# A change to a kernel

A Trainium2 kernel in raw Bass. Each change is traced through the code before it is run; then its result is given, and at the end why.

## The inputs

From the reference program:

~~~python
D_MODEL = 1024
BATCH = 1
SEQ = 256
DEPTH = 2
HEAD_DIM = 64
RET_HEADS = 4
RET_DK = 64
RET_DV = 128
DIL_HEADS = 4
SB_HEADS = 4
MIX_WIDTH = RET_HEADS * RET_DV + DIL_HEADS * HEAD_DIM + SB_HEADS * HEAD_DIM
IN_SIZES = (RET_HEADS * RET_DK, RET_HEADS * RET_DK, RET_HEADS * RET_DV, RET_HEADS * RET_DV,
            DIL_HEADS * HEAD_DIM, DIL_HEADS * HEAD_DIM, DIL_HEADS * HEAD_DIM,
            SB_HEADS * HEAD_DIM, SB_HEADS * HEAD_DIM, SB_HEADS * HEAD_DIM)
IN_WIDTH = sum(IN_SIZES)
D_FF = 2816
BLOCK = 128
RET_CHUNK = 128
WINDOWS = (128, 512, 2048)
DILATIONS = (1, 4, 16)
ROPE_THETA = 10000.0
ALPHA = (2.0 * DEPTH) ** 0.25
BETA = (8.0 * DEPTH) ** -0.25
LN_EPS = 1e-5
GN_EPS = 1e-6
FFN_RES = 0.5
N_MOD = 9
GRID_W = 64
CTX_LEN = 256
N_Q_HEADS = 8
N_KV_HEADS = 2
ATTN_WIDTH = N_Q_HEADS * HEAD_DIM
KV_WIDTH = N_KV_HEADS * HEAD_DIM
Q_BLOCK = 128
POOL_WINDOWS = (2, 4, 8, 16)
N_POOL_GROUPS = 4
POOL_GROUP_DIM = 128
CONV_WIDTH = D_MODEL
CONV_K = 3
def setup_inputs(seed=0):
    out = dict(first_inputs(seed))
    for name, value in second_inputs(seed + 1).items():
        if name != "x":
            out[name + "_2"] = value
    return out
def setup_inputs(seed=0):
    import zlib
    import numpy as np
    out = dict(_drawn_inputs(seed))
    spreads = {}
    factors = {'b_ada': 5.326,
     'ctx_2': 8.0,
     'c_ctx_2': 5.193,
     'b_mod_2': 8.0,
     'q_norm_g_2': 8.0,
     'k_norm_g_2': 8.0,
     'pool_scale_2': 8.0}
    for name, (base, spread) in spreads.items():
        noise = np.random.default_rng([zlib.crc32(name.encode()), seed]).standard_normal(out[name].shape)
        drawn = base * np.exp(spread * noise) if base else spread * noise
        out[name] = __import__('jax').numpy.asarray(drawn.astype(out[name].dtype))
    for name, factor in factors.items():
        out[name] = (out[name] * factor).astype(out[name].dtype)
    return out
~~~

## The kernel

This version passes the check below. Parts that the changes do not touch are left out, as marked.

~~~python
from contextlib import ExitStack
import numpy as np
import concourse.bass as bass
from concourse import mybir
F32 = mybir.dt.float32
R32 = mybir.dt.float32r
ALU = mybir.AluOpType
ACT = mybir.ActivationFunctionType
AX_X = mybir.AxisListType.X
P = 128
S = 256
TT = S // P
D = 1024
KC = D // P
FF = 2816
TILES = FF // P
STEP = 2 * P
PAIRS = (TILES - 2) // 4
# ... lines 19 to 24 left out
QH = 8
EXPERTS = 16
CAP = 2 * S // EXPERTS
NEG = -1.0e30
ALPHA = (2.0 * LAYERS) ** 0.25
LN_EPS, GN_EPS, NORM_EPS = 1e-5, 1e-6, 1e-6
RQ, RK, RV, RG, DQ, DK, DV, SQ, SK, SV = 0, 256, 512, 1024, 1536, 1792, 2048, 2304, 2560, 2816
RET, DIL, STB = 0, 1, 2
QCOL, KCOL, VCOL, VW = (RQ, DQ, SQ), (RK, DK, SK), (RV, DV, SV), (RDV, HD, HD)
MOD2 = 9 * LAYERS
CTX_ROW = MOD2 + 6 * LAYERS
JOBS = CTX_ROW + 2
FIRST_JOBS = 2
JOBS_LAYER = 3 * PAIRS
assert FIRST_JOBS + LAYERS * JOBS_LAYER == JOBS
MIX_IN_USES = IN_W * D // (P * 2048)
MIX_USES = MIX_IN_USES + D * D // (P * 2048)
MIX_S = tuple(6 + u % 6 for u in range(MIX_IN_USES)) + (0, 1, 2, 6)
MIX_GROUPS = (3, 4, 5, 0, 1, 2)
# ... lines 44 to 50 stand in the diff
SPARE = 7
FEW = 2 * CAP
FEW_BANKS = (0, 1, 2, 3, 5, 6, 7, 0)
UT_TURNS = [0, 1, 3, 4, 5, 7, 9, 10, 11, 12]
ATT = [(DIL, 0), (STB, 0), (DIL, 1), (STB, 1), (RET, 0), (RET, 1)]
class Steps:
    def __init__(self, sem, names):
        self.s, self.names, self.next = sem, list(names), 0
    def at(self, name, inst=0):
        return inst * len(self.names) + self.names.index(name) + 1
    def sig(self, name):
        assert self.names[self.next] == name, (self.names[self.next], name)
        self.next = (self.next + 1) % len(self.names)
        return self.s
def stack_constants():
    i = np.arange(P, dtype=np.float64)
    t = np.arange(S, dtype=np.float32)
    out = {}
    out["ident"] = np.eye(P, dtype=np.float32)
    out["ones"] = np.ones((P, P), np.float32)
# ... lines 71 to 102 left out
    for g, w in enumerate((2, 4, 8, 16)):
# ... lines 104 to 109 left out
CONSTS = ("ident", "ones", "later", "strict", "decay", "windows", "closed", "rope1")
MIXER_ONLY = ("later", "strict", "decay", "windows", "closed", "rope1")
CONSTS2 = ("pool", "w_grp", "rope2", "qk_gain", "p_scale", "w_router", "conv_w", "slot_no")
def build(nc, A, out):
    with ExitStack() as ctx:
        def sb(name, shape):
            return ctx.enter_context(nc.sbuf_tensor(name, shape, F32))
# ... lines 117 to 124 left out
        with nc.sbuf_tensor("below_parts", [P, 8, 2048], F32):
            with nc.sbuf_tensor("parts", [P, 19968], R32) as parts:
# ... lines 127 to 129 left out
        W = sb("W", [P, SLOTS, 2048])
        tmp = sb("tmp", [P, TT, D])
        scr = sb("scr", [P, SCR])
        W_mod = sb("W_mod", [P, 2, 2048])
        qm = sb("qm", [P, 12, S])
        x_tok = sb("x_tok", [P, TT, D])
        uT = sb("uT", [P, KC, S])
        y_tok = tmp
        first_mod = [W_mod[:, 0, :], W_mod[:, 1, :]] + [W[:, s, :] for s in (6, 7, 3, 4, 5)] + [W_mod[:, 0, :]]
        gate_att = sb("gate_att", [P, 2, D])
        gate_row, att_0 = gate_att[:, 0, :], gate_att[:, 1, :]
        gain_row = sb("gain_row", [P, D])
        mod_acc = sb("mod_acc", [P, D])
        mod_bias = sb("mod_bias", [P, 256])
        mod_out = sb("mod_out", [P, 256])
        first_row = [mod_out, mod_acc[:, 0:256]]
        cond = sb("cond", [P, JOBS, KC])
        cond_now = sb("cond_now", [P, KC, 32])
        mix_bias = [mod_bias, cond_now[:, :, :].rearrange("p k n -> p (k n)")]
        mix_acc = [mod_acc, att_0, mod_acc, mod_acc, mod_acc]
        cvec = sb("cvec_sb", [P, 2, 3, KC])
        ctx_mod = cvec[:, 0, 0:2, :]
        shift_c = sb("shift_c", [P, KC])
        scale_c = sb("scale_c", [P, KC])
        u_scale = sb("u_scale", [P, KC])
# ... lines 155 to 161 stand in the diff
        neg_max = sb("neg_max", [P, 2, 4])
        den = sb("den", [P, 16])
        key_max = sb("key_max", [P, 16])
        K = {n: sb("k_" + n, list(A[n].shape)) for n in CONSTS if n not in MIXER_ONLY}
        k_mixer = sb("k_mixer", [P, 2048])
        at = 0
        for n in MIXER_ONLY:
            size = int(np.prod(A[n].shape[1:]))
            K[n] = k_mixer[:, at:at + size]
            at += size
        assert at == 2048
        K["decay"] = K["decay"].rearrange("p (h s) -> p h s", h=NH)
        K["rope1"] = K["rope1"].rearrange("p (n t k) -> p n t k", n=4, t=TT)
        psum = ctx.enter_context(nc.psum_tensor("psum", [P, 8, 512], F32))
        def part(of, at, *shape):
            n = int(np.prod(shape))
            v = of[:, at:at + n]
            names = "abcd"[:len(shape)]
            if len(shape) > 1:
# ... lines 181 to 189 left out
        d_hi = part(parts, 8192, 2, D)
        d_lo = part(parts, 10240, 2, D)
        u_hi = part(parts, 12288, KC, S)
        u_lo = part(parts, 14336, KC, S)
        h_hi = part(parts, 16384, 2, S)
        h_lo = part(parts, 16896, 2, S)
# ... lines 196 to 275 left out
        pe_down = sem("pe_down")
# ... lines 277 to 284 left out
        acc_t0 = sem("first_token_tile_summed")
# ... lines 286 to 299 left out
        m_pe = steps("mixer_pe", "p30 p31 p40 p41 p50 qk2 p51 qk3 p00 qk4 qk5 A0 p01 A1 B0 p10 C0 A2 B1 p11 C1 A3 B2 p20 C2 "
                     "qk0 qk1 B3 A4 C3 A5 p21 C4 C5 out".split())
        m_act = steps("mixer_act", "ev30 ev31 ev40 ev41 ev50 qk2 ev51 ev00 qk4 exp0 ev01 ln1 PT0 ev10 exp2 a1 ev11 PT2 ln3 "
                      "ev20 qk0 a3 ev21 silu_g gn_sqrt".split())
        m_dve = steps("mixer_dve", "rot1 qk3 qk5 max0 p0 na1 rot0 lk1 max2 s1 y0 am1 p2 y1 na3 lk3 y2 qk1 s3 r4 am3 r5 y3 "
                      "gn_var y".split())
        m2_pe = steps("mix2_pe", "c0 c1 p00 p01 p10 p11 p02 p12 kT q pool0 pool1 S0 S1 grp0 grp1 T0 S2".split()
# ... lines 307 to 309 left out
        m2_act = steps("mix2_act", "c0 c1 p00 p01 p10 p11 rms p02 p12 kT q e0 e1 grp0 grp1 PT0".split()
# ... lines 311 to 327 left out
        FFN_TILES = 2 * LAYERS * TILES
        MIXIN_S, MIXOUT_S = (7, 0, 6, 1, 2), (3, 4, 5, 8)
        STEPS = 2 * PAIRS + 1
        LAYER_FILLS = [STEPS + 1] * 3 + [STEPS] * 3 + [3] + [2] * 5
        fills = [LAYERS * n for n in LAYER_FILLS]
        before = {}
# ... lines 334 to 347 left out
        def _(sp):
# ... lines 349 to 380 left out
            def step_weights(l, k, parity, j, used, between=lambda: None):
# ... lines 382 to 388 left out
                between()
# ... lines 390 to 393 left out
            def ffn_stream(l, k):
                base = 1 + l * (2 * TILES) + k * TILES
# ... lines 396 to 398 left out
                if k == 1:
                    for c in (2, 3):
                        mod_chunk(l * JOBS_LAYER + (FIRST_JOBS + 2 * PAIRS - 1), c, PAIRS - 1)
                    sp.wait_ge(m_pe.s, m_pe.at("out", l))
                with sp.Fori(0, PAIRS) as i:
                    for r in range(2):
                        def chunk(c):
                            mod_chunk(l * JOBS_LAYER + i + (FIRST_JOBS + 2 * PAIRS * k), c)
                        step_weights(l, k, r + 1, i * 2 + (r + 1), base + i * 4 + 2 * r, lambda: chunk(2 * r))
                        chunk(2 * r + 1)
            for l in range(LAYERS):
                ffn_stream(l, 0)
                def mix_chunks(first, end):
                    for n in range(first, end):
                        mod_chunk(l * JOBS_LAYER + (FIRST_JOBS + PAIRS + n // 4), n % 4, n // 4)
                for u in range(MIX_USES):
# ... lines 415 to 419 left out
                    elif u < 6:
                        sp.wait_ge(pe_down, l * (2 * TILES) + (1 + TILES))
                    elif s >= 6:
                        last = u - 6 if u < MIX_IN_USES else s
                        sp.wait_ge(m_pe.s, m_pe.at(f"p{MIX_GROUPS[last // 2]}1", l))
# ... lines 425 to 446 left out
            for g in range(4):
                if g == 3:
                    sp.wait_ge(pe_down, 1 + FFN_TILES)
                rows_of(A["w_mix_out"], MIXOUT_S[g], g)
            def spread_block(layer, b, to, done):
                for n, w in enumerate((A["w_exp_gate"], A["w_exp_up"])):
                    sp.dma_start(to[:, 4 * n:4 * n + 4, :], w[layer, 1, P * b:P * b + P, :].rearrange("p (q n) -> p q n", n=256)
                                 ).then_inc(done, 16)
            def gate_up_block(layer, e, b, to, done):
                for n, w in enumerate((A["w_exp_gate"], A["w_exp_up"])):
# ... lines 457 to 482 left out
            def expert_stream(layer):
# ... lines 484 to 494 left out
                with sp.Fori(3, EXPERTS) as e:
# ... lines 496 to 503 left out
            first_slots(0, [(s, (pe_down, 1 + FFN_TILES)) for s in (9, 10, 11)])
# ... lines 505 to 530 left out
        def _(pool):
            pool.memset(mod_bias[:, :], 0.0).then_inc(zeroed, 1)
            pool.dma_start(cvec[:, 0, :, :], A["cvec"]).then_inc(s_cvec, 16)
            def columns(s, row, need=None):
# ... lines 535 to 539 left out
                for n, dst in enumerate((shift_c, scale_c)):
# ... lines 541 to 569 left out
            for name in CONSTS:
                if name not in MIXER_ONLY:
                    pool.dma_start(K[name][:], A[name]).then_inc(s_const, 16)
# ... lines 573 to 575 left out
            for l in range(LAYERS):
                for k in range(3):
# ... lines 578 to 582 left out
                    if s == 0:
                        for name in MIXER_ONLY:
                            pool.dma_start(K[name], A[name]).then_inc(s_mixer_const, 16)
# ... lines 586 to 612 left out
        def _(pe):
            ident = K["ident"]
            def keep_running(bank, n):
                for _ in range(n):
                    pe.matmul(psum[:, bank, 0:256], ident[:, :], K["ones"][:, :].unsqueeze(1).to_broadcast([P, 2, P]),
                              start=True, stop=True, skip_group_check=True)
            def mod_quarter(job, done, c, bank=6, first=None):
# ... lines 620 to 628 left out
                for kk in range(2):
                    for q in range(4):
                        ins = pe.matmul(psum[32 * q:32 * q + 32, bank, 0:256], cond_now[:, 2 * c + kk, :],
                                        part(w, 0, 2, D)[:, kk, 256 * q:256 * q + 256],
                                        start=(c == 0 and kk == 0), stop=(c == 3 and kk == 1), skip_group_check=True)
                ins.then_inc(mod_freed[c % 2], 1)
            def mod_sum(job, bank=6, acc=mod_acc):
                pe.wait_ge(mod_freed[1], job * 2 + 2)
                pe.wait_ge(mod_taken, job)
                for q in range(4):
                    ins = pe.matmul(psum[32 * q:32 * q + 32, bank, 0:256], K["ones"][:, 0:32], acc[:, 256 * q:256 * q + 256],
                                    start=True, stop=True, skip_group_check=True)
# ... lines 641 to 657 left out
            def turn_tiles(first, waits=None):
                for t in range(TT):
                    if waits:
                        keep_running(0 if t else 7, waits[t])
                    turn_tile(first + t, t)
                if waits:
                    keep_running(0, waits[2])
            def turned_first(inst, kc):
                if kc % 2 == 0:
                    pe.wait_ge(tr_first, 4 * UT_TURNS.index(inst) + kc // 2 + 1)
            def turned(inst):
                if inst in UT_TURNS:
                    pe.wait_ge(tr_first, 4 * UT_TURNS.index(inst) + 4)
                pe.wait_ge(tr_act, inst + 2)
                pe.wait_ge(tr_dve, inst + 2)
            def ffn(l, k):
                f0 = 1 + l * (2 * TILES) + k * TILES
                def gate_up(t, i=0):
                    pe.wait_ge(lo_gu, f0 + i * 4 + (t + 1))
                    if t >= 2:
                        pe.wait_ge(dve_h, f0 + i * 4 + (t - 1))
                    for g in range(2):
                        for n, (w, u) in enumerate(((gu_hi, u_hi), (gu_lo, u_hi), (gu_hi, u_lo))):
                            if t == 0 and g == 0 and n == 2:
                                pe.wait_ge(u_low, l * 2 + (k + 1))
                            for kc in range(KC):
                                ins = pe.matmul(psum[:, 4 + t % 2, S * g:S * g + S], w[:, t % 2, g, kc, :],
# ... lines 685 to 712 stand in the diff
                    w = part(W[:, at[kc // 2], :], 0, 2, D)
                    for h in halves:
                        ins = pe.matmul(psum[:, 2 * t + h, :], src(kc)[:, P * t:P * t + P], w[:, kc % 2, 512 * h:512 * h + 512],
                                        start=(kc == order[0]), stop=(kc == order[-1]), skip_group_check=True)
                return ins
            def mixer(l):
                if l == 0:
                    pe.wait_ge(s_mixer_const, 16 * len(MIXER_ONLY))
                def slot(u):
                    s = MIX_S[u]
                    n = STEPS // 2 + 2 if s < 3 else MIX_S[:u + 1].count(s)
                    pe.wait_ge(landed[s], (l * LAYER_FILLS[s] + n) * 16)
                    return s
                def project(g, t, bank):
                    for kc in range(KC):
                        u = 2 * MIX_GROUPS.index(g) + kc // 4
                        s = slot(u) if kc % 4 == 0 else MIX_S[u]
                        ins = pe.matmul(psum[:, bank, :], uT[:, kc, P * t:P * t + P],
                                        part(W[:, s, :], 0, 4, 512)[:, kc % 4, :], start=(kc == 0), stop=(kc == KC - 1))
                    ins.then_inc(m_pe.sig(f"p{g}{t}"), 1)
                def row_sum(n):
                    mod_sum(l * JOBS_LAYER + (FIRST_JOBS + PAIRS + n), MIX_BANK[n], mix_acc[n])
                def heads_turned(g, bank):
                    kind, hb = g // 2, g % 2
                    for n, col in enumerate((QCOL[kind], KCOL[kind])):
# ... lines 738 to 753 left out
                def second(b):
# ... lines 755 to 761 left out
                    else:
                        pe.wait_ge(m_dve.s, m_dve.at(f"lk{b}", l))
                        for hh in range(2):
                            lk = stb_z[:, hh, :]
                            pe.matmul(bk[:, hh, 0:3 * P], K["later"][:, :], lk, start=True, stop=False, skip_group_check=True)
                            ins = pe.matmul(bk[:, hh, P:S], K["ones"][:, :], lk[:, S:3 * P], start=False, stop=True,
                                            skip_group_check=True)
# ... lines 769 to 823 left out
                pe.wait_ge(mod_taken, l * JOBS_LAYER + (FIRST_JOBS + 2 * PAIRS - 2))
# ... lines 825 to 862 left out
                pe.wait_ge(mod_taken, l * JOBS_LAYER + (FIRST_JOBS + 2 * PAIRS - 1))
# ... lines 864 to 871 left out
                times_rows(y_now, at, 0, (0, 1, 2, 3), order).then_inc(acc_t0, 1)
# ... lines 873 to 875 left out
            for job in range(FIRST_JOBS):
                for c in range(4):
                    if 4 * job + c == 6:
                        pe.wait_ge(s_const, 16 * (len(CONSTS) - len(MIXER_ONLY)))
                        turn_tiles(1)
# ... lines 881 to 891 left out
            for l in range(LAYERS):
                if l:
                    turn_tiles(6 * l + 1, (16, 0, 5))
                turned(l * 4)
                ffn(l, 0)
                turn_tiles(6 * l + 3, (12, 0, 3))
                turned(l * 4 + 1)
                mixer(l)
                turn_tiles(6 * l + 5, (1, 6, 5))
# ... lines 901 to 915 left out
            for t, b in ((0, 0), (0, 1), (1, 0), (1, 1), (0, 2), (1, 2)):
                if t == 0 and b < 2:
                    pe.wait_ge(m2_act.s, m2_act.at(f"c{b}"))
                for n, g in enumerate(((0, 1), (2,), (3, 4))[b]):
# ... lines 920 to 926 left out
            for n, src in enumerate((ctx_kv[:, 0, 0:P], ctx_kv[:, 1, 0:P], proj2[:, 0, 512:640], proj2[:, 1, 512:640])):
# ... lines 928 to 962 left out
            for n in range(16):
# ... lines 964 to 968 left out
                for c, v in enumerate((ctx_kv[:, 0, kv:kv + HD], ctx_kv[:, 1, kv:kv + HD],
# ... lines 970 to 989 left out
            times_rows(lambda kc: uT[:, kc, :], at, 0, (0, 1, 2, 3), order).then_inc(acc_t0, 1)
            times_rows(lambda kc: uT[:, kc, :], at, 1, (0, 1, 2, 3), order, (0,)).then_inc(acc_half, 1)
            times_rows(lambda kc: uT[:, kc, :], at, 1, (0, 1, 2, 3), order, (1,)).then_inc(m2_pe.sig("out"), 1)
            def experts(layer):
# ... lines 994 to 1034 left out
                def gate_up(e, first=False, extra=False):
# ... lines 1036 to 1040 left out
                    for b in range(KC):
# ... lines 1042 to 1055 left out
                        for q in range(4):
                            ins = pe.matmul(psum[32 * q:32 * q + 32, 4, :].rearrange("p (g n) -> p g n", g=2),
                                            xeT[:, b, 0:CAP] if first else xe_now[:, b, :], w[:, :, q, :],
                                            start=(b == 0), stop=(b == KC - 1),
                                            skip_group_check=True)
# ... lines 1061 to 1077 left out
                def down(e, first=False):
                    pe.wait_ge(e_act.s, e_act.at("hT", e + EXPERTS * layer))
                    for c in range(KC):
                        s = KC + c // 2
                        if c % 2 == 0:
                            if not first and c == 6:
                                keep_running(5, 1)
                            pe.wait_ge(landed[s], expert_landed(layer, s, e, first))
                        for q in range(4):
                            ins = pe.matmul(psum[32 * q:32 * q + 32, 6, 0:256], e_hT[:, c % 2, 32 * (c // 2):32 * (c // 2) + 32],
                                            part(W[:, s, :], 0, 2, D)[:, c % 2, 256 * q:256 * q + 256],
                                            start=(c == 0), stop=(c == KC - 1), skip_group_check=True)
                        if c % 2:
                            ins.then_inc(e_pe.sig(f"d{c // 2}"), 1)
                def added(e, first=False):
# ... lines 1093 to 1099 left out
                    for tt in range(TT):
                        for h in range(2):
                            ins = pe.matmul(psum[:, 2 * tt + h, :], GT[:, P * tt:P * tt + P], R[:, 512 * h:512 * h + 512],
                                            start=first, stop=True, skip_group_check=True)
                        ins.then_inc(e_out, 1)
                def expert_end(e):
                    gates_turned()
                    hidden_turned(e)
                    down(e)
# ... lines 1109 to 1113 left out
                down(0, first=True)
# ... lines 1115 to 1120 left out
                with pe.Fori(2, EXPERTS) as e:
# ... lines 1122 to 1124 left out
            turn_tiles(17, (13, 0, 5))
            turned(11)
            for fb in range(KC):
                if fb >= 2:
                    pe.wait_ge(cv_dve.s, cv_dve.at(f"f{fb - 2}"))
                for n, p in ([(n, p) for p in range(3) for n in range(3)] if fb == 0 else
# ... lines 1131 to 1141 left out
                    for kc in range(KC):
                        ins = pe.matmul(o, w[:, kc, :], u[:, kc, :], start=(n != 1 and p == 0 and kc == 0),
                                        stop=(p == 2 and kc == KC - 1), skip_group_check=True)
# ... lines 1145 to 1152 left out
            times_rows(conv_out, at, 0, (6, 7), range(KC)).then_inc(acc_t0, 1)
# ... lines 1154 to 1157 left out
        def _(act):
# ... lines 1159 to 1163 left out
            def turn_tiles(inst, s, split=False):
                act.wait_ge(tr_pe, inst * 4 + 3)
                for kc in range(KC // 2):
                    src = psum[:, 6, P * kc:P * kc + P]
                    ins = act.activation(uT[:, kc, P:S], src, copy, bias=u_shift[:, kc:kc + 1], scale=u_scale[:, kc:kc + 1])
                    if kc == 1 and inst in ROUTER_TURNS:
                        ins.then_inc(routed_act, 1)
                if split:
                    act.drain()
                    ins = act.activation(u_hi[:, 0:4, :], uT[:, 0:4, :], copy)
                ins.then_inc(tr_act, 1)
            def turn_first(inst, s):
                act.wait_ge(cols_ready, s + 1)
                for kc in range(KC // 2 if inst in SHARED_TURNS else KC):
                    if kc % 4 == 0:
                        act.wait_ge(tr_pe, inst * 4 + kc // 4 + 1)
                    src = psum[:, 4 + kc // 4, P * (kc % 4):P * (kc % 4) + P]
                    ins = act.activation(uT[:, kc, 0:P], src, copy, bias=u_shift[:, kc:kc + 1], scale=u_scale[:, kc:kc + 1])
                    if kc % 2:
                        ins.then_inc(tr_first, 1)
            def root(s, t):
                act.wait_ge(pn_var, 2 * s + t + 1)
                if s in SQUARED or (s in HALVED and t == 0):
                    var = stats[:, 2 * t + 1, 0:1]
                    act.activation(psum[:, 2 * t:2 * t + 2, :], part(tmp[:, t, :], 0, 2, 512), ACT.Square, bias=stats[:, 2 * t, 1:2],
                                   scale=1.0 / 32, accum_out=var)
                    act.drain()
# ... lines 1191 to 1196 stand in the diff
                    root(s - 1, 1)
                turn_first(inst, s)
                if s - 1 not in SQUARED:
                    root(s - 1, 1)
                turn_tiles(inst, s, split)
            def weights(l, k, t, i=0):
                q = (t // 2 + k) % 2
                fill0 = l * LAYER_FILLS[3 * q] + (0, (PAIRS + 2, PAIRS)[q])[k]
                return 3 * q, (fill0 + i + (t // 4 + 1)) * 16
            def high_gate_up(l, k, t, i=0):
                f0 = 1 + l * (2 * TILES) + k * TILES
                b, n = weights(l, k, t, i)
                if t % 2 == 0:
                    act.wait_ge(landed[b], n)
                    act.wait_ge(landed[b + 1], n)
                act.wait_ge(pe_gu, f0 + i * 4 + (t - 1) if t else max(f0 - 1, 1))
                for g in range(2):
                    ins = act.activation(gu_hi[:, t % 2, g, :, :],
                                         part(W[:, b + g, :], 0, KC, STEP)[:, :, P * (t % 2):P * (t % 2) + P], copy)
                ins.then_inc(hi_gu, 1)
            def ffn(l, k, then=None):
                f0 = 1 + l * (2 * TILES) + k * TILES
                def high_down(t, i=0):
# ... lines 1220 to 1222 left out
                    act.wait_ge(pe_down, f0 + i * 4 + (t - 1) if t else f0)
                    act.activation(d_hi[:, t % 2, :], part(W[:, b + 2, :], 0, 2, D)[:, t % 2, :], copy
                                   ).then_inc(hi_d, 1)
                def silu(t, i=0):
                    act.wait_ge(pe_gu, f0 + i * 4 + (t + 1))
                    if t >= 1:
                        act.wait_ge(dve_h, f0 + i * 4 + (t - 1))
                    act.activation(silu_g[:, t % 2, :], psum[:, 4 + t % 2, 0:S], ACT.Silu).then_inc(act_silu, 1)
                high_down(0)
                silu(0)
                with act.Fori(0, PAIRS) as i:
                    for t in range(1, 5):
                        high_gate_up(l, k, t + 1, i)
                        high_down(t, i)
                        silu(t, i)
                        if t == 4:
                            mod_row(l * JOBS_LAYER + i + (FIRST_JOBS + 2 * PAIRS * k))
                high_down(TILES - 1)
                if then is not None:
                    high_gate_up(*then, 0)
# ... lines 1243 to 1248 stand in the diff
                def evacuate(g, t, bank):
                    act.wait_ge(m_pe.s, m_pe.at(f"p{g}{t}", l))
                    act.activation(proj[:, t, 512 * g:512 * g + 512], psum[:, bank, :], copy).then_inc(m_act.sig(f"ev{g}{t}"), 1)
                def row_out(n):
                    mod_row(l * JOBS_LAYER + (FIRST_JOBS + PAIRS + n))
                def heads(g, bank):
                    kind, hb = g // 2, g % 2
                    bk = psum[:, bank, :]
                    act.wait_ge(m_pe.s, m_pe.at(f"qk{g}", l))
                    for hh in range(2):
                        rows_ = slice(64 * hh, 64 * hh + 64)
                        act.activation(qm[rows_, NH * kind + 2 * hb + hh, :], bk[rows_, 0:S], copy)
                    act.activation(kT[:, 2 * kind + hb, :], bk[:, S:2 * S], copy).then_inc(m_act.sig(f"qk{g}"), 1)
                def exps(b):
                    act.wait_ge(m_dve.s, m_dve.at(f"max{b}", l))
                    for hh in range(2):
                        for t in range(TT):
                            blk = att[b % 2][:, hh, 0:P] if t == 0 else att[b % 2][:, hh, P:3 * P]
                            ins = act.activation(blk, blk, ACT.Exp, bias=neg_max[:, b // 2, 2 * hh + t:2 * hh + t + 1])
                    ins.then_inc(m_act.sig(f"exp{b}"), 1)
                def logs(b):
# ... lines 1270 to 1272 left out
                    act.activation(stb_l, stb_l, ACT.Ln, bias=K["ones"][:, 0:1]).then_inc(m_act.sig(f"ln{b}"), 1)
# ... lines 1274 to 1315 left out
                act.activation(rstd[:, :], rstd[:, :], ACT.Sqrt).then_inc(m_act.sig("gn_sqrt"), 1)
# ... lines 1317 to 1323 left out
            for l in range(LAYERS):
                if l == 0:
                    turn_first(0, 0)
                    turn_tiles(0, 0, split=True)
                    high_gate_up(0, 0, 1)
                else:
                    norm_turn(3, 4, split=True)
# ... lines 1331 to 1335 left out
                norm_turn(3 * l + 2, 4 * l + 3, split=True)
                mod_row(l * JOBS_LAYER + (FIRST_JOBS + 2 * PAIRS - 1))
                ffn(l, 1, (1, 0) if l == 0 else None)
            act.wait_ge(ctx_cols, 32)
            act.activation(ctx_mod[:, 1, :], ctx_mod[:, 1, :], copy, bias=K["ones"][:, 0:1])
# ... lines 1341 to 1352 left out
            turn_tiles(9, 6)
# ... lines 1354 to 1364 left out
            act.activation(stats[:, 0:4, :], stats[:, 0:4, :], ACT.Sqrt).then_inc(m2_act.sig("rms"), 1)
# ... lines 1366 to 1394 left out
            def experts(layer):
# ... lines 1396 to 1410 left out
                                   scale=u_scale[:, kc:kc + 1]).then_inc(r_act.sig(f"s{kc}"), 1)
                def hidden_out(E):
                    act.wait_ge(e_pe.s, e_pe.at("hT", E))
                    act.activation(e_hT[:, :, :], part(psum[:, 5, :], 0, 4, P)[:, 0:2, :], copy).then_inc(e_act.sig("hT"), 1)
                def rows_out(E):
                    act.wait_ge(e_pe.s, e_pe.at("d3", E))
                    for q in range(2):
                        ins = act.activation(R[32 * q:32 * q + 32, 256 * q:256 * q + 256], psum[32 * q:32 * q + 32, 6, 0:256], copy)
                    ins.then_inc(e_act.sig("R"), 1)
                silu(EXPERTS * layer)
                hidden_out(EXPERTS * layer)
                rows_out(EXPERTS * layer)
                silu(EXPERTS * layer + 1)
                for kc in (0, 2, 4, 6):
                    rest_out(kc)
                hidden_out(EXPERTS * layer + 1)
                rows_out(EXPERTS * layer + 1)
                with act.Fori(2, EXPERTS) as e:
                    E = e + EXPERTS * layer
# ... lines 1430 to 1435 stand in the diff
                at = 3 * fb + n
                if fb % 2 == 0:
                    s = 3 * (fb // 2) + n
                    act.wait_ge(landed[s], slot_landed("cin", s))
                if at == 3:
                    act.wait_ge(pn_x, 18)
                if at >= 5:
                    act.wait_ge(cv_pe.s, cv_pe.at(f"f{(at - 5) // 3}a" if (at - 5) % 3 == 0 else f"f{(at - 5) // 3}"))
                act.activation(conv_hi[at % 5], conv_weight(fb, n), copy).then_inc(conv_high, 1)
            for n in range(3):
                conv_rounded(0, n)
            norm_turn(8, 11, split=True)
            for fb in range(KC):
                if fb < KC - 1:
                    for n in range(3):
                        conv_rounded(fb + 1, n)
                act.wait_ge(cv_pe.s, cv_pe.at(f"f{fb}"))
                if fb >= 2:
                    act.wait_ge(cv_dve.s, cv_dve.at(f"f{fb - 2}"))
# ... lines 1455 to 1462 left out
        def _(dve):
# ... lines 1464 to 1482 left out
                if bias is mod_bias:
                    dve.wait_ge(bias_landed, job * 16 + (16 - 16 * odd))
                else:
                    dve.wait_ge(odd_bias, 16 * odd)
                if row is None:
                    dve.wait_ge(mod_stored, job * 16)
                    row = mod_out
                dve.tensor_tensor(row[:, :], psum[:, bank, 0:256], bias[:, :], add).then_inc(mod_taken, 1)
            def columns(s, evacuated=None):
                dve.wait_ge(*((cols_landed, s * 64) if s else (pe_cols, 1)))
                if evacuated is not None:
                    dve.wait_ge(*evacuated)
                if s:
                    dve.scalar_tensor_tensor(u_scale[:, :], scale_c[:, :], 1.0, gain_c[:, :], add, mul)
                    dve.scalar_tensor_tensor(u_shift[:, :], scale_c[:, :], 1.0, bias_c[:, :], add, mul)
                    dve.drain()
                    dve.tensor_tensor(u_shift[:, :], u_shift[:, :], shift_c[:, :], add).then_inc(cols_ready, 1)
                else:
# ... lines 1501 to 1507 stand in the diff
                        ins = dve.tensor_scalar(uT[:, kc, 0:P], psum[:, 5, P * (kc % 4):P * (kc % 4) + P],
                                                u_scale[:, kc:kc + 1], u_shift[:, kc:kc + 1], mul, add)
                        if kc % 2:
                            ins.then_inc(tr_first, 1)
                dve.wait_ge(tr_pe, inst * 4 + 4)
                for kc in range(KC // 2, KC):
                    src = psum[:, 7, P * (kc % 4):P * (kc % 4) + P]
                    ins = dve.tensor_scalar(uT[:, kc, P:S], src, u_scale[:, kc:kc + 1], u_shift[:, kc:kc + 1], mul, add)
# ... lines 1516 to 1522 stand in the diff
                ins.then_inc(tr_dve, 1)
                if split:
                    dve.drain()
                    for h in (1, 0):
                        if h == 0:
                            dve.wait_ge(tr_act, inst + 2)
                        ks = slice(4 * h, 4 * h + 4)
                        ins = dve.tensor_tensor(u_lo[:, ks, :], uT[:, ks, :], u_hi[:, ks, :].bitcast(F32), sub)
                    ins.then_inc(u_low, 1)
            def times_gain(s):
                dve.wait_ge(gain_landed, s * 16)
                for t in range(TT):
                    ins = dve.tensor_tensor(x_tok[:, t, :], x_tok[:, t, :], gain_row[:, :], mul)
                ins.then_inc(x_gained, 1)
            def plus_bias(s):
                dve.wait_ge(lnb_landed, s * 16)
                for t in range(TT):
                    ins = dve.tensor_tensor(x_tok[:, t, :], x_tok[:, t, :], gain_row[:, :], add)
                ins.then_inc(x_biased, 1)
            def norm(s, summed, alpha, res, eps, last=False):
# ... lines 1543 to 1546 left out
                if last:
# ... lines 1548 to 1561 left out
                def moments(t):
# ... lines 1563 to 1565 left out
                    dve.tensor_scalar(inv[:, t:t + 1], mv[:, t, 1:2], eps, None, add).then_inc(pn_var, 1)
# ... lines 1567 to 1572 left out
                def scaled(t):
                    dve.wait_ge(pn_sqrt, 2 * s + t + 1)
                    dve.reciprocal(inv[:, t:t + 1], rstd[:, t:t + 1])
                    dve.drain()
                    if last:
                        dve.scalar_tensor_tensor(tmp[:, t, :], tmp[:, t, :], mv[:, t, 0:1], gain_row[:, :], sub, mul)
                        dve.drain()
                        dve.scalar_tensor_tensor(x_tok[:, t, :], tmp[:, t, :], inv[:, t:t + 1], bias_late[:, :], mul, add
                                                 ).then_inc(pn_x, 1)
                    else:
                        dve.tensor_scalar(x_tok[:, t, :], tmp[:, t, :], mv[:, t, 0:1], inv[:, t:t + 1], sub, mul).then_inc(pn_x, 1)
# ... lines 1584 to 1605 left out
            def low_gate_up(l, k, t, i=0):
                f0 = 1 + l * (2 * TILES) + k * TILES
                b = 3 * ((t // 2 + k) % 2)
                dve.wait_ge(hi_gu, f0 + i * 4 + (t + 1))
                dve.wait_ge(pe_gu, f0 + i * 4 + (t - 1) if t else max(f0 - 1, 1))
                for g in range(2):
                    ins = dve.tensor_tensor(gu_lo[:, t % 2, g, :, :],
                                            part(W[:, b + g, :], 0, KC, STEP)[:, :, P * (t % 2):P * (t % 2) + P],
                                            gu_hi[:, t % 2, g, :, :].bitcast(F32), sub)
                ins.then_inc(lo_gu, 1)
            def ffn(l, k, then=None):
                f0 = 1 + l * (2 * TILES) + k * TILES
                s = 3 * l + 2 * k
                def low_down(t, i=0):
                    b = 3 * ((t // 2 + k) % 2)
                    dve.wait_ge(hi_d, f0 + i * 4 + (t + 1))
                    dve.wait_ge(pe_down, f0 + i * 4 + (t - 1) if t else f0)
                    dve.tensor_tensor(d_lo[:, t % 2, :], part(W[:, b + 2, :], 0, 2, D)[:, t % 2, :],
                                      d_hi[:, t % 2, :].bitcast(F32), sub).then_inc(lo_d, 1)
                def hidden(t, i=0):
                    dve.wait_ge(act_silu, f0 + i * 4 + (t + 1))
                    if t >= 1:
                        dve.wait_ge(pe_down, f0 + i * 4 + (t - 1))
                    h_, hi, lo = h_now[:, t % 2, :], h_hi[:, t % 2, :], h_lo[:, t % 2, :]
                    dve.tensor_tensor(h_, silu_g[:, t % 2, :], psum[:, 4 + t % 2, S:2 * S], mul)
                    dve.drain()
                    dve.tensor_copy(hi, h_)
                    dve.drain()
                    dve.tensor_tensor(lo, h_, hi.bitcast(F32), sub).then_inc(dve_h, 1)
# ... lines 1635 to 1638 left out
                with dve.Fori(0, PAIRS) as i:
                    for t in range(1, 5):
                        low_gate_up(l, k, t + 1, i)
                        low_down(t, i)
                        hidden(t, i)
                        job = l * JOBS_LAYER + i + (FIRST_JOBS + 2 * PAIRS * k)
                        done = l * JOBS_LAYER + i + 2 * PAIRS * k
# ... lines 1646 to 1649 left out
                low_down(TILES - 1)
                if s:
                    plus_bias(s)
                if then is not None:
                    low_gate_up(*then, 0)
                hidden(TILES - 1)
                if then is not None:
                    low_gate_up(*then, 1)
            def rotate(l, kind, table):
                for t in range(TT):
# ... lines 1660 to 1663 left out
                    c_, s_ = (K["rope1"][:, 2 * table + n, t, :] for n in range(2))
# ... lines 1665 to 1672 left out
            def mixer_row(l, n):
                job = l * JOBS_LAYER + (FIRST_JOBS + PAIRS + n)
                mod_row(job, (pe_mod, job - FIRST_JOBS + 2), MIX_BANK[n], None, mix_bias[n % 2], 2 * l + (n + 1) // 2)
            def mixer(l):
                if l == 0:
                    dve.wait_ge(s_mixer_const, 16 * len(MIXER_ONLY))
                def mixer_blocks(n, first=0, end=KC):
                    job = l * JOBS_LAYER + (FIRST_JOBS + PAIRS + n)
# ... lines 1681 to 1697 left out
                def maxima(b):
                    dve.wait_ge(m_pe.s, m_pe.at(f"A{b}", l))
                    a, closed = att[b % 2], K["closed"]
# ... lines 1701 to 1706 left out
                def weighted(b):
                    dve.wait_ge(m_act.s, m_act.at(f"exp{b}", l))
                    for hh in range(2):
                        a, d = att[b % 2][:, hh, :], den[:, 4 * (b // 2) + 2 * hh:4 * (b // 2) + 2 * hh + 2]
                        dve.scalar_tensor_tensor(a[:, 0:P], a[:, 0:P], 1.0, K["windows"][:, P:S], mul, mul, accum_out=d[:, 0:1])
                        ins = dve.scalar_tensor_tensor(a[:, P:3 * P], a[:, P:3 * P], 1.0, K["windows"][:, :], mul, mul,
# ... lines 1713 to 1730 left out
                def mask_own(x):
                    dve.tensor_tensor(x[:, :, 0:P], x[:, :, 0:P], both(K["strict"][:, :], P), mul)
                    return dve.tensor_tensor(x[:, :, S:3 * P], x[:, :, S:3 * P], both(K["strict"][:, :], P), mul)
# ... lines 1734 to 1751 left out
                def decayed(b):
                    dve.wait_ge(m_pe.s, m_pe.at(f"A{b}", l))
                    h = 2 * ATT[b][1]
                    dve.tensor_tensor(att[b % 2][:, :, 0:S], pair(b)[:, :, 0:S], K["decay"][:, h:h + 2, :], mul)
                    dve.tensor_tensor(att[b % 2][:, :, S:3 * P], pair(b)[:, :, S:3 * P], K["decay"][:, h:h + 2, 0:P], mul
# ... lines 1757 to 1810 left out
                                          mv[:, n, 0:1], rstd[:, n:n + 1], sub, mul)
                dve.drain()
                dve.wait_ge(m_act.s, m_act.at("silu_g", l))
                dve.tensor_tensor(y_tok[:, :, 0:512], y_tok[:, :, 0:512], proj[:, :, RG:RG + 512], mul).then_inc(m_dve.sig("y"), 1)
                for b in range(2):
                    dve.wait_ge(tr_pe, (l * 4 + 2) * 4 + b + 3)
                    ins = dve.tensor_copy(uT[:, 2 * b:2 * b + 2, :], part(psum[:, 6 + b, :], 0, 2, S))
                ins.then_inc(tr_dve, 1)
                mixer_blocks(4, 4, KC)
            for sem_ in (hi_gu, hi_d, lo_gu, lo_d, pe_gu, pe_down, act_silu, dve_h, tr_act, tr_dve, pe_mod):
                dve.engine_nop().then_inc(sem_, 1)
            dve.wait_ge(cond_sig, 1)
            dve.tensor_tensor(cvec[:, 0, :, :], cvec[:, 0, :, :], cvec[:, 1, :, :], mul)
            dve.drain()
            for n, (a, b) in enumerate(((0, MOD2), (MOD2, CTX_ROW), (CTX_ROW, JOBS))):
                dve.tensor_copy(cond[:, a:b, :], cvec[:, 0, n, :].unsqueeze(1).to_broadcast([P, b - a, KC]))
            dve.engine_nop().then_inc(cond_made, 1)
            dve.wait_ge(zeroed, 1)
            for job in range(FIRST_JOBS):
# ... lines 1830 to 1840 stand in the diff
                ffn(l, 0)
                columns(s + 1, (tr_act, 4 * l + 2))
                norm(s, ((acc_t0, s + 1), (pe_down, l * (2 * TILES) + (1 + TILES))), ALPHA, 0.5, LN_EPS)
                turn_tiles(4 * l + 1)
                times_gain(s + 1)
                mixer(l)
                for t in range(2):
                    low_gate_up(l, 1, t)
                mixer_row(l, 4)
                columns(s + 2, (tr_act, 4 * l + 3))
                norm(s + 1, ((acc_t0, s + 2), (acc_half, l + 1), (m_pe.s, m_pe.at("out", l))), ALPHA, 1.0, LN_EPS)
                turn_tiles(4 * l + 3, split=True)
                ffn(l, 1, (1, 0) if l == 0 else None)
                if l == LAYERS - 1:
                    dve.engine_nop().then_inc(tr_dve, 1)
                columns(s + 3, (tr_act, 4 * l + 5))
                norm(s + 2, ((acc_t0, s + 3), (pe_down, l * (2 * TILES) + (1 + 2 * TILES))), ALPHA, 0.5, LN_EPS)
            turn_tiles(9)
            times_gain(6)
# ... lines 1860 to 1920 left out
            norm(6, ((acc_t0, 7), (acc_half, LAYERS + 1), (m2_pe.s, m2_pe.at("out"))), ALPHA, None, NORM_EPS)
            def experts(layer):
# ... lines 1923 to 2003 left out
                with dve.Fori(3, EXPERTS) as e:
# ... lines 2005 to 2008 left out
            turn_tiles(10)
# ... lines 2010 to 2018 left out
            turn_tiles(11, split=True)
# ... lines 2020 to 2040 left out
            norm(8, ((acc_t0, 8), (acc_half, LAYERS + 2), (cv_pe.s, cv_pe.at("out"))), ALPHA, None, NORM_EPS)
            turn_tiles(12)
            experts(1)
            norm(9, ((e_out, 4 * EXPERTS - 1), (e_out, 4 * EXPERTS)), ALPHA, None, NORM_EPS, last=True)
# ... lines 2045 to 2080 left out
~~~

## The check

Each version is built for the chip and then run in the instruction-level simulator with its race detector on. The run must end, and the outputs must be finite and agree with the reference within bounds. A version can fail by a data race, a semaphore race, a deadlock, NaN or inf, wrong values, a read of memory that it has not written, or a refusal by the build. The simulator fills memory that was never written with NaN and refuses most reads of bytes that still belong to an earlier tile. The race detector takes semaphore waits and drains, with what follows from them, as order. Queue order serves between TensorE's matmuls and transposes, except in the row-tile case below; on another engine it does not order a compute instruction's write after an earlier compute instruction's read, whatever the distance. It also counts as data races, when nothing orders them, two engines on one PSUM bank and 32-partition quadrant, reads included; two matmuls from different row tiles of one tiling mode into one bank and quadrant; and two Pool instructions in which different Q7 cores both read or both write the same 16 partitions, the cores being counted from each operand's start partition. A wait on an engine's compute instruction covers its earlier compute instructions. Most reads of SBUF or PSUM bytes last written under another tensor's name are refused, padding included.

## Change 1, to the kernel above

~~~diff
--- before.py
+++ after.py
@@ -44,7 +44,7 @@
 SQUARED = (0, 2, 3, 7, 9)
 HALVED = (1, 4, 6, 8)
 ROUTER_TURNS = (10, 12)
-SHARED_TURNS = (1, 4, 5, 11)
+SHARED_TURNS = (0, 1, 4, 5, 11)
 MIX_BANK = (3, 3, 3, 1, 6)
 MIX_CHUNKS = {2: (0, 2), 6: (2, 6), 8: (6, 10), 9: (10, 12), 10: (12, 14), 11: (14, 16), 12: (16, 18)}
 SLOTS = 12
@@ -155,7 +155,8 @@
         u_shift = sb("u_shift", [P, KC])
         gain_c = sb("gain_c", [P, KC])
         bias_c = sb("bias_c", [P, KC])
-        inv = sb("inv", [P, TT])
+        inv = sb("inv", [P, TT + 1])
+        root_one = inv[:, TT:TT + 1]
         stats = sb("stats", [P, 8, 6])
         mv = sb("mv", [P, 8, 2])
         rstd = sb("rstd", [P, 8])
@@ -685,28 +686,42 @@
                                                 u[:, kc, :], start=(n == 0 and kc == 0),
                                                 stop=(n == 2 and kc == KC - 1))
                     ins.then_inc(pe_gu, 1)
-                def down(t, i=0):
+                passes = ((h_hi, d_hi), (h_hi, d_lo), (h_lo, d_hi))
+                def down_rows(t, tt, ns=range(3)):
+                    for n in ns:
+                        h_, w = passes[n]
+                        for h in range(2):
+                            ins = pe.matmul(psum[:, 2 * tt + h, :], h_[:, t % 2, P * tt:P * tt + P],
+                                            w[:, t % 2, 512 * h:512 * h + 512], start=(t == 0 and n == 0),
+                                            stop=(t == TILES - 1 and n == 2), skip_group_check=True)
+                    return ins
+                def down_ready(t, i=0):
                     pe.wait_ge(lo_d, f0 + i * 4 + (t + 1))
                     pe.wait_ge(dve_h, f0 + i * 4 + (t + 1))
-                    for tt in range(TT):
-                        for n, (h_, w) in enumerate(((h_hi, d_hi), (h_hi, d_lo), (h_lo, d_hi))):
-                            for h in range(2):
-                                ins = pe.matmul(psum[:, 2 * tt + h, :], h_[:, t % 2, P * tt:P * tt + P],
-                                                w[:, t % 2, 512 * h:512 * h + 512], start=(t == 0 and n == 0),
-                                                stop=(t == TILES - 1 and n == 2), skip_group_check=True)
-                        if t == TILES - 1 and tt == 0:
-                            ins.then_inc(acc_t0, 1)
-                    ins.then_inc(pe_down, 1)
+                def down(t, i=0):
+                    down_ready(t, i)
+                    down_rows(t, 0)
+                    down_rows(t, 1).then_inc(pe_down, 1)
                 gate_up(0)
                 gate_up(1)
                 down(0)
-                with pe.Fori(0, PAIRS) as i:
+                def four(i, last):
                     for t in range(1, 5):
                         gate_up(t + 1, i)
                         if t == 3:
                             mod_sum(l * JOBS_LAYER + i + (FIRST_JOBS + 2 * PAIRS * k))
-                        down(t, i)
-                down(TILES - 1)
+                        if t < 4 or not last:
+                            down(t, i)
+                with pe.Fori(0, PAIRS - 1) as i:
+                    four(i, False)
+                four(PAIRS - 1, True)
+                down_ready(TILES - 2)
+                down_rows(TILES - 2, 0)
+                down_rows(TILES - 2, 1, (0, 2))
+                down_ready(TILES - 1)
+                down_rows(TILES - 1, 0).then_inc(acc_t0, 1)
+                down_rows(TILES - 2, 1, (1,)).then_inc(pe_down, 1)
+                down_rows(TILES - 1, 1).then_inc(pe_down, 1)
                 pe.wait_ge(mod_taken, l * JOBS_LAYER + (FIRST_JOBS + PAIRS + 2 * PAIRS * k))
             def times_rows(src, at, t, blocks, order, halves=(0, 1)):
                 for kc in blocks:
@@ -1191,6 +1206,8 @@
                     act.activation(rstd[:, t:t + 1], var, ACT.Sqrt, bias=LN_EPS if s < 6 else NORM_EPS).then_inc(pn_sqrt, 1)
                 else:
                     act.activation(rstd[:, t:t + 1], inv[:, t:t + 1], ACT.Sqrt).then_inc(pn_sqrt, 1)
+            def roots_next():
+                act.activation(root_one[:, :], K["ones"][:, 0:1], ACT.Sqrt)
             def norm_turn(s, inst, split=False):
                 root(s - 1, 0)
                 if s - 1 in SQUARED:
@@ -1243,6 +1260,7 @@
                 silu(TILES - 1)
                 if then is not None:
                     high_gate_up(*then, 1)
+                roots_next()
             def mixer(l):
                 if l == 0:
                     act.wait_ge(s_mixer_const, 16 * len(MIXER_ONLY))
@@ -1430,6 +1448,8 @@
                     silu(E)
                     hidden_out(E)
                     rows_out(E)
+                roots_next()
+            roots_next()
             norm_turn(7, 10)
             experts(0)
             def conv_rounded(fb, n):
@@ -1501,7 +1521,7 @@
                     dve.tensor_copy(u_shift[:, :], psum[:, 2, 0:KC])
                     dve.tensor_scalar(u_scale[:, :], psum[:, 2, KC:2 * KC], 1.0, None, add).then_inc(cols_ready, 1)
                 dve.drain()
-            def turn_tiles(inst, split=False, between=lambda: None):
+            def turn_tiles(inst, split=False):
                 if inst in SHARED_TURNS:
                     dve.wait_ge(tr_pe, inst * 4 + 2)
                     for kc in range(KC // 2, KC):
@@ -1516,7 +1536,6 @@
                     if kc == KC // 2 + 1 and inst in ROUTER_TURNS:
                         ins.then_inc(routed_dve, 1)
                 if split:
-                    between()
                     dve.wait_ge(tr_first, 4 * UT_TURNS.index(inst) + 4)
                     dve.drain()
                     ins = dve.tensor_copy(u_hi[:, 4:8, :], uT[:, 4:8, :])
@@ -1830,11 +1849,12 @@
                 if job:
                     dve.wait_ge(s_x, 16)
                     dve.engine_nop().then_inc(pn_x, 2)
+                    low_gate_up(0, 0, 0)
                 mod_row(job, (mod_freed[1], 2 * job + 2), job, first_row[job])
             columns(0)
             for l in range(LAYERS):
                 s = 3 * l
-                turn_tiles(4 * l, split=True, between=(lambda: None) if l else (lambda: low_gate_up(0, 0, 0)))
+                turn_tiles(4 * l, split=True)
                 if l == 0:
                     low_gate_up(0, 0, 1)
                     dve.wait_ge(mod_stored, 16 * FIRST_JOBS)
~~~

### Trace

1. The hunks in order.
   - `SHARED_TURNS` gains 0: DVE takes kc 4..7 of token tile 0 in turn 0 (bank 5, `uT`, `tr_first`).
   - `inv` grows to [P,3], and `root_one` is its column 2.
   - The PE `ffn` has `down` split into `down_ready` and `down_rows`. The last of the five trips is unrolled, and the tail is reordered (banks 0..3, `pe_down`, `acc_t0`).
   - ACT gains `roots_next`, a Sqrt of `K["ones"]` into `root_one`. It is called after each `ffn`, after each `experts`, and before `norm_turn(7, 10)`.
   - DVE `turn_tiles` loses `between`, and `low_gate_up(0, 0, 0)` moves into the job loop at job 1.

2. Turn 0, ACT side. `turn_first(0, 0)` now runs kc 0..3, which reads bank 4 at `tr_pe` >= 1 and gives two `tr_first` increments. DVE waits `tr_pe` >= 2, reads bank 5 for kc 4..7, writes `uT[:, kc, 0:P]`, and gives two more. The total stays 4. PE `turned(0)` waits for 4, and so does DVE before its split copy. No printed wait takes a partial count for instance 0.

3. Are the scale and shift ready for DVE? `columns(0)` writes both on DVE and ends in `dve.drain()`, just before `turn_tiles(0)`. Bank 5 is next written by `gate_up(1)` after `turned(0)`, which also needs `tr_dve` >= 2. ACT copies only `uT[:, 0:4, :]`, its own blocks, after a drain. DVE copies blocks 4..7, its own, after a drain. This part closes.

4. Moved `low_gate_up(0, 0, 0)`: f0 = 1, so it waits `hi_gu` >= 2 and `pe_gu` >= 1. DVE's own nops supply 1 each, and a `dve.drain()` lies between. The missing `hi_gu` comes from ACT `high_gate_up(0, 0, 0)`, which needs slots 0 and 1 landed. The wait now sits before DVE's `mod_row(1)` and `columns(0)`. Could ACT be waiting for either first? The ACT preamble is left out. The printed ACT sequence resumes at `turn_first(0, 0)`, which needs `cols_ready`, and `high_gate_up(0, 0, 1)` follows it, so tile 0's rounding lies in the omitted preamble. Its exact neighbours cannot be settled; no printed line forms a cycle. The `pn_x` nop of 2 stands before the new wait, so PE's first `turn_tiles` at quarter 6 is not held back, and PE can finish the quarters.

5. Does writing `gu_lo` early hit live bytes? `below_parts` is 16384 words, and `W` is 24576 words over the same start, so parts words 0..8191 lie under W slots 8..11. The startup modulation rows use slots 6, 7, 3, 4, 5 and `W_mod`. No overlap appears.

6. FFN counts. TILES = 22, PAIRS = 5. Tile 0 is outside the loop, trips i = 0..3 cover tiles 1..16, and `four(4, True)` does gate_up for 18..21 and down for 17..19. `mod_sum` runs once in each trip, five in all. After down(19), `pe_down` = f0+20. `down_ready(20)` asks f0+21 of `lo_d` and `dve_h`, which is what `down(4, 4)` asked. Parity 20 % 2 = 4 % 2 = 0.

7. PE now reaches `down_ready(21)` while `pe_down` is still f0+20. Producers of tile 21: `high_down(21)` and `low_down(21)` ask f0+20, and so does `hidden(21)`. All are met. `silu(21)` asks `dve_h` f0+20, also met.

8. A longer cycle is possible with `then=(1, 0)`: DVE runs `low_gate_up(1, 0, 0)` before `hidden(21)`, so it needs ACT's rounding and thus new slots 0 and 1. With k = 1, slots 0..2 last held tiles 18 and 19, since (9+1) % 2 = 0. The printed stream passes `used` as base + 4i + 2r, the count after exactly the two old tiles. By that pattern the first refill asks 45-2 = 43 = f0+20 with f0 = 23, which DVE's `low_gate_up(19)` and `low_down(19)` give. The first step's line is left out; no printed wait names f0+21 of `pe_down`. `pe_gu` >= 44 is met by gate_up(20). No cycle follows.

9. Accumulation. For tt = 1, tile 20 runs passes 0 and 2, then pass 1 later, then tile 21. Each (tile, pass, half) occurs once. `start` needs t == 0, and `stop` falls on tile 21 pass 2, the last write of each bank. Matmuls complete in program order, as the Trainium skill's TensorE page says. Only the rounding order of the sums changes.

10. Early `acc_t0` is the delicate place. DVE then normalises tile 0 into `tmp[:, 0, :]`, while PE still reads for tt = 1. `tmp` starts at word 24576, which is parts word 8192 = `d_hi[:, 0, :]`. Tile 20 has parity 0, so a delayed pass with `d_hi` would race. The delayed one is `(1,)`, that is (h_hi, d_lo), reading `d_lo[:, 0, :]` at 10240 and `h_hi` at 16384. Passes 0 and 2, which read `d_hi[:, 0]`, precede the `acc_t0` matmul. Tile 21 reads `d_hi[:, 1]` = `tmp[:, 1]`, which is guarded in `norm` by `pe_down` f0+22.

11. Do other writers reach `d_lo[0]` or `h_hi[0]` early? The next `low_down(0)` asks f0+22, the total after both final increments. The mixer evacuations follow later PE work. Banks 0 and 1 are untouched by PE after `acc_t0`, while banks 2 and 3 are PE's alone until `pe_down`. ACT's Square for t = 0 goes to banks 0 and 1.

12. `roots_next`: who wrote `K["ones"]`? The Pool DMA did. PE waits `s_const` >= 32 before the turn, and ACT waits `tr_pe` after it, so ACT is ordered before the first call after `ffn(0, 0)`. Column 2 has no reader, and the printed `inv` accesses are single columns 0 and 1, so DVE's bytes are disjoint. Repeated ACT writes are separated by round trips through PE and DVE waits. Operands are fp32 SBUF [P,1], legal for ScalarE. The growth is 4 bytes.

13. `between` loses its only printed user in the same diff. Forecast: the riskiest new access is the delayed tile-20 pass beside DVE's write of `tmp[:, 0, :]`. It closes because `down_rows(TILES - 2, 1, (1,))` avoids `d_hi`. The residual risk is the omitted ACT preamble and first-refill lines in steps 4 and 8, either of which could give a hang. A pass is expected.

Verdict before the run: it passes the check (chance of passing: 82 in 100).

### Result

The version passed the check. It also gave the right result on a Trainium2 chip.

## Why change 1 passed

A near version failed with a data race:

~~~text
RaceCondition: Single-core race (core 0)
WRITE(tmp) without proper synchronization with prior op READ(parts) which is PE instruction #1440, but this WRITE is only synchronized with PE instructions through #1437.
Prior Instruction I-1994 :  PE Matmult out=[dt.float32@psum_set+1024:[[4096, 128], [1, 512]]] in=[dt.float32r@parts_set+8192:[[19968, 128], [1, 512]], dt.float32r@parts_set+17024:[[19968, 128], [1, 128]]] start_tensor_calc=False stop_tensor_calc=False tile_size=(128, 128) tile_position=(0, 0) 
[cut]
~~~

From that version to this one:

~~~diff
--- before.py
+++ after.py
@@ -718,8 +718,8 @@
                 down_ready(TILES - 2)
                 down_rows(TILES - 2, 0)
-                down_rows(TILES - 2, 1, (0,))
+                down_rows(TILES - 2, 1, (0, 2))
                 down_ready(TILES - 1)
                 down_rows(TILES - 1, 0).then_inc(acc_t0, 1)
-                down_rows(TILES - 2, 1, (1, 2)).then_inc(pe_down, 1)
+                down_rows(TILES - 2, 1, (1,)).then_inc(pe_down, 1)
                 down_rows(TILES - 1, 1).then_inc(pe_down, 1)
                 pe.wait_ge(mod_taken, l * JOBS_LAYER + (FIRST_JOBS + PAIRS + 2 * PAIRS * k))
~~~

The delicate place is the window after `down_rows(TILES - 1, 0).then_inc(acc_t0, 1)`. That signal lets DVE start the norm on token tile 0 in `tmp[:, 0, :]`, while PE still has token tile 1 to finish. By the printed sizes `tmp[:, 0, :]` lies over `d_hi[:, 0, :]` (parts word 8192), which is the weight buffer of tile 20.

`down_rows(TILES - 2, 1, (0, 2))` issues both tile-20 passes that read `d_hi` before the signal. Only `(1,)` comes after it, and that pass reads `h_hi` and `d_lo`. Tile 21 reads `d_hi[:, 1, :]`, under `tmp[:, 1, :]`, whose use waits for the final `pe_down`.

The near version left pass 2 in `(1, 2)`. Its message shows a PE read at parts 8192 with a stationary operand at 17024. That is `h_lo[:, 0, 128:256]`, since 16896 + 128 = 17024, so it is pass 2 of token tile 1, first half. The write is ordered only through #1437. Pass 1 then takes two matmuls and #1440 is the first of pass 2, so #1437 is likely the `acc_t0` matmul. The deciding rule comes from the check and the message: a wait on a PE instruction covers earlier ones, not later ones.

The trace in hindsight. The forecast was right. Step 10 decided it: it placed `tmp[:, 0, :]` on `d_hi[:, 0, :]` and found that the delayed pass reads `d_lo` and `h_hi`, which the near version's message confirms from the other side. Recounted and sound: f0+20 after down(19), f0+21 for `down_ready(20)`, 43 and 44 in step 8, 24576 as parts word 8192 in step 10. Steps 4 and 8 rested on left-out lines, the ACT preamble and the first weight step; the result settles that neither hangs. Step 5 likewise took the startup overlap from a partial view, and the run reports no race there.

To carry over. When a completion signal is moved ahead of part of an accumulation, list every operand that the later matmuls still read, and compare its bytes, across aliased names, with what the signal's waiter writes.
